# A change to a kernel

A Trainium2 kernel in raw Bass. Each change is traced through the code before it is run; then its result is given, and at the end why.

## The inputs

From the reference program:

~~~python
D_MODEL = 1024
BATCH = 1
SEQ = 256
DEPTH = 2
DEC_BATCH = 8
DEC_SEQ = 1
PAST_LEN = 1024
PAGE_SIZE = 128
N_META = 16
N_EVEN = (DEPTH + 1) // 2
N_ODD = DEPTH // 2
CHUNK = 128
RET_HEADS = 4
RET_DK = 64
RET_DV = 128
S5_WIDTH = 512
S5_GROUP = 16
S5_GROUPS = S5_WIDTH // S5_GROUP
S5_STATE = 64
RWKV_HEAD = 64
RWKV_WIDTH = 512
RWKV_HEADS = RWKV_WIDTH // RWKV_HEAD
LORA_W = 64
LORA_A = 64
LORA_G = 128
RWKV_PROJ = 3 * RWKV_WIDTH + LORA_W + LORA_A + LORA_G
RWKV_GN_EPS = 64e-5
MLA_HEADS = 8
Q_LORA = 384
KV_LORA = 256
QK_NOPE = 64
QK_ROPE = 32
V_HEAD = 64
MLA_WIDTH = MLA_HEADS * V_HEAD
MLA_SCALE = (QK_NOPE + QK_ROPE) ** -0.5
ROPE_THETA = 10000.0
N_EGROUPS = 4
E_PER_GROUP = 4
N_EXPERTS = N_EGROUPS * E_PER_GROUP
FINE_TOPK = 2
D_EXPERT = 256
DN_ALPHA = (2 * DEPTH) ** 0.25
DN_BETA = (8 * DEPTH) ** -0.25
EVEN_IN = 2 * RET_HEADS * RET_DK + 2 * RET_HEADS * RET_DV + S5_WIDTH
EVEN_OUT = RET_HEADS * RET_DV + S5_WIDTH
ODD_OUT = RWKV_WIDTH + MLA_WIDTH
~~~

The reference program's inputs, by name, type and shape:

~~~text
x_prompt: float32 [1, 256, 1024]
x_sample: float32 [8, 1, 1024]
state_ret: float32 [1, 8, 4, 64, 128]
state_s5_re: float32 [1, 8, 32, 64]
state_s5_im: float32 [1, 8, 32, 64]
state_wkv: float32 [1, 8, 8, 64, 64]
state_shift: float32 [1, 8, 1792]
cache_kv: float32 [80, 1, 128, 256]
cache_krope: float32 [80, 1, 128, 32]
page_table: int32 [8, 8]
meta_tokens: float32 [16, 1024]
ev_w_in: float32 [1, 1024, 2048]
ret_gn_g: float32 [1, 512]
ret_gn_b: float32 [1, 512]
s5_a_re: float32 [1, 32, 64]
s5_a_im: float32 [1, 32, 64]
s5_log_dt: float32 [1, 32]
s5_b_re: float32 [1, 32, 64, 16]
s5_b_im: float32 [1, 32, 64, 16]
s5_c_re: float32 [1, 32, 16, 64]
s5_c_im: float32 [1, 32, 16, 64]
s5_d: float32 [1, 512]
s5_w_glu: float32 [1, 512, 512]
s5_b_glu: float32 [1, 512]
ev_w_out: float32 [1, 1024, 1024]
od_w_in: float32 [1, 1024, 2464]
rwkv_mu: float32 [1, 1792]
rwkv_w0: float32 [1, 512]
rwkv_w2: float32 [1, 64, 512]
rwkv_a0: float32 [1, 512]
rwkv_a2: float32 [1, 64, 512]
rwkv_g2: float32 [1, 128, 512]
rwkv_k_k: float32 [1, 512]
rwkv_k_a: float32 [1, 512]
rwkv_r_k: float32 [1, 8, 64]
rwkv_gn_g: float32 [1, 512]
rwkv_gn_b: float32 [1, 512]
mla_q_norm: float32 [1, 384]
mla_w_qb: float32 [1, 384, 768]
mla_kv_norm: float32 [1, 256]
mla_w_uk: float32 [1, 256, 8, 64]
mla_w_uv: float32 [1, 256, 8, 64]
od_w_out: float32 [1, 1024, 1024]
ln1_g: float32 [2, 1024]
ln1_b: float32 [2, 1024]
ln2_g: float32 [2, 1024]
ln2_b: float32 [2, 1024]
moe_w_coarse: float32 [2, 1024, 4]
moe_b_coarse: float32 [2, 4]
moe_w_fine: float32 [2, 4, 1024, 4]
moe_b_fine: float32 [2, 4, 4]
moe_w_gate: float32 [2, 16, 1024, 256]
moe_w_up: float32 [2, 16, 1024, 256]
moe_w_down: float32 [2, 16, 256, 1024]
~~~

## The kernel

This version passes the check below. Parts that the changes do not touch are left out, as marked.

~~~python
import itertools
import math
from contextlib import ExitStack
import numpy as np
import concourse.bass as bass
from concourse import mybir
F32 = mybir.dt.float32
I32 = mybir.dt.int32
ALU = mybir.AluOpType
ACT = mybir.ActivationFunctionType
AX = mybir.AxisListType
P = 128
D = 1024
KD = D // P
NM, SEQ, NB = 16, 256, 8
NPR = NM + SEQ
NT = NPR + NB
# ... lines 18 to 23 left out
ALPHA = 4.0 ** 0.25
RH, RDK, RDV = 4, 64, 128
SG_N, SC_N, SP_N = 32, 16, 64
GP = SG_N // 2
# ... lines 28 to 42 left out
CAP = 64
NQ = NE // 2
BIG = 1.0e30
CONSTS = [("ident", P), ("ones", P), ("blk", P), ("id64", 64), ("perm64", P), ("perm32", P),
          ("cosd", NT), ("sind", NT), ("cosr", NT), ("sinr", NT),
# ... lines 48 to 54 stand in the diff
    COFF[_n] = (_o, _w)
    _o += _w
NCONST = _o
def const_table():
    c = {n: np.zeros((P, w), np.float64) for n, w in CONSTS}
    i = np.arange(P)
    c["ident"] = np.eye(P)
    c["ones"][:] = 1.0
    c["id64"] = (i[:, None] % 64 == np.arange(64)[None, :]).astype(float)
# ... lines 64 to 70 left out
    pos = np.concatenate([np.arange(NPR), np.full(NB, PAST)]).astype(np.float32)
    for d, names in ((64, ("cosd", "sind")), (32, ("cosr", "sinr"))):
        inv = (10000.0 ** (-np.arange(0, d, 2, dtype=np.float32) / np.float32(d))).astype(np.float32)
        ang = (pos[None, :] * inv[:, None]).astype(np.float32)[i % (d // 2)]
        c[names[0]], c[names[1]] = np.cos(ang.astype(np.float64)), np.sin(ang.astype(np.float64))
    logg = np.log1p(-np.exp2(-5.0 - np.arange(RH)))
    x = np.arange(NPR)
    diff = x[None, :] - i[:, None]
    c["retmask"] = np.concatenate([np.where(diff >= 0, np.exp(logg[h] * np.maximum(diff, 0)), 0.0) for h in range(RH)], 1)
    c["kdec"] = np.stack([np.exp(logg[h] * np.maximum(NPR - 1 - (128 * t + i), 0)) for t in range(3) for h in range(RH)], 1)
    h_of = (i // 4) % RH
    c["gam"] = np.exp(logg[h_of])[:, None]
    c["selbh"] = ((i[:, None] // 4 // RH == np.arange(RH * NB)[None, :] % NB) &
                  (h_of[:, None] == np.arange(RH * NB)[None, :] // NB)).astype(float)
# ... lines 85 to 87 left out
    ca, cb = a % WC, np.arange(WC)[None, :]
    c["strictT"] = (ca < cb).astype(float)
    c["m2T"] = ((ca // 2 == cb // 2) & (ca < cb)).astype(float)
    c["m2N"] = ((ca // 2 == cb // 2) & (cb < ca)).astype(float)
    c["id32"] = (ca == cb).astype(float)
    for s in (2, 4, 8, 16):
        c[f"off{s}"] = ((ca // (2 * s) == cb // (2 * s)) & (ca // s > cb // s)).astype(float)
    c["scan"] = np.broadcast_to((x % WC != 0).astype(float), (P, NPR))
    c["causal"] = np.where(b <= a, 0.0, -BIG)
    c["curmask"] = np.where(i[:, None] // 32 + 4 * (np.arange(2 * NB)[None, :] // NB) == np.arange(2 * NB)[None, :] % NB, 0.0, -BIG)
    c["rank"] = np.broadcast_to(np.array([4.0, 3.0, 2.0, 1.0]), (P, 4))
    c["eps"] = np.broadcast_to(np.array([1e-5, 64e-5, 1e-6, 0.0]), (P, 4))
    c["before"] = (a < b).astype(float)
# ... lines 101 to 106 stand in the diff
        ("rwkv_a0", 4), ("rwkv_k_k", 4), ("rwkv_k_a", 4), ("rwkv_r_k", 4), ("rwkv_gn_g", 4), ("rwkv_gn_b", 4),
        ("mla_q_norm", 3), ("mla_kv_norm", 2), ("ln1_g", 16), ("ln1_b", 16), ("ln2_g", 16), ("ln2_b", 16)]
VOFF = {}
_o = 0
for _n, _w in VECS:
    VOFF[_n] = _o
    _o += _w
NVEC = _o
NSLOT = 6
SLOTF = 2048
EV_ORDER = [6, 7, 0, 1, 2, 3, 4, 5]
S_EV, S_GLU, S_EVO = 0, 8, 9
S_MOE = [13, 78]
NEXTRA = 3
S_OD = 61
S_QB, S_UKV, S_ODO = 71, 73, 74
# ... lines 123 to 128 left out
    def claim(self):
        if not (isinstance(self.n, int) and self.n < self.deep):
            self.eng.wait_ge(self.free, self.n - (self.deep - 1))
        return self._next()
    def take(self):
        self.eng.wait_ge(self.full, self.n + 1)
        return self._next()
# ... lines 136 to 142 left out
    def mark(self, ins, sem):
        ins.then_inc(sem, 1)
        self.n[sem.name] = self.n.get(sem.name, 0) + 1
    def do(self, ins, sem=None):
        sem = self.own if sem is None else sem
        self.mark(ins, sem)
        self.eng.wait_ge(sem, self.n[sem.name])
# ... lines 150 to 165 left out
HOME = slot_homes()
BEFORE = {n: max((m for m in range(n) if HOME[m] == HOME[n]), default=None) for n in HOME}
def program(nc, a, outs):
    sems = {}
    with ExitStack() as ctx:
        def sb(name, shape, dt=F32):
            return ctx.enter_context(nc.sbuf_tensor(name, shape, dt))
        def sem(name):
            return ctx.enter_context(nc.semaphore(name))
        def ev(name):
            if name not in sems:
                sems[name] = sem(name)
            return sems[name]
# ... lines 179 to 183 left out
        XT = sb("x_fm", [P, KD, NT])
        RES = sb("residual", [P, KD, NT])
        SLOT = sb("weight_slots", [P, NSLOT, SLOTF])
        S = sb("scratch", [P, SCRATCH])
# ... lines 188 to 193 left out
        v_full, v_free, a_full, a_free = sem("v_full"), sem("v_free"), sem("a_full"), sem("a_free")
        w_in = [sem(f"w_in{i}") for i in range(NSLOT + NEXTRA)]
        dve_step, act_step, pool_step = sem("dve_step"), sem("act_step"), sem("pool_step")
        def dram(name, shape):
            return nc.dram_tensor(name, shape, F32, kind="Internal").ap()
        u_dram = dram("u_tok_dram", [NT, 512])
        srow_dram = dram("srow_dram", [NB, 1024])
        def cst(name):
            o, w = COFF[name]
            return CST[:, o:o + w]
# ... lines 204 to 206 left out
        def part(o, *dims):
            n = int(np.prod(dims))
            assert o + n <= SCRATCH, (o, dims)
            v = S[:, o:o + n]
            if len(dims) == 1:
                return v
            names = "abcd"[:len(dims)]
            return v.rearrange("p (" + " ".join(names) + ") -> p " + " ".join(names), **dict(zip(names[1:], dims[1:])))
        def slot_view(n, k, c, o=0):
            i = HOME[n]
            v = SLOT[:, i, o:o + k * c] if i < NSLOT else part(EXTRA + SLOTF * (i - NSLOT), SLOTF)[:, o:o + k * c]
            return v.rearrange("p (k c) -> p k c", k=k)
        def resv(o, *dims):
            v = RES[:, :, :].rearrange("p k t -> p (k t)")[:, o:o + int(np.prod(dims))]
            if len(dims) == 1:
                return v
            names = "abcd"[:len(dims)]
            return v.rearrange("p (" + " ".join(names) + ") -> p " + " ".join(names), **dict(zip(names[1:], dims[1:])))
        ident = cst("ident")
        eps = {1e-5: cst("eps")[:, 0:1], 64e-5: cst("eps")[:, 1:2], 1e-6: cst("eps")[:, 2:3]}
        QK, GATE, VF, UF = (part(o, 4, NT) for o in (M_QK, M_GATE, M_VF, M_UF))
        XTOK, VROW = part(M_R4, 3, D), part(M_R4 + 3072, P)
        UTOK = part(M_R4, 3, 512)
        BI = part(M_R1, 2, GP, CL, SC_N)
        UC = part(M_R4, CL, 512)
        TP = part(M_R2, 2, GP, CL, SC_N)
        BIT = part(M_R2, 2, GP, P)
        TD = part(M_R3, 2, GP, CL + 1, SC_N)
# ... lines 235 to 237 left out
        CP = part(M_R5, 2, GP, CL + 1, SC_N)
        UG = resv(0, SG_N, UCOL)
        UCQ = part(M_INJ, 2, 8, CL, SC_N)
        INJ = part(M_INJ, 2, GP, UCOL)
        HS = part(M_HS, 2, GP, HCOL)
        BRAW, CN = part(M_HS, 2, GP, SC_N), part(M_HS + 512, 2, 2, P)
        PW = part(M_PW, 2, CL + 1, GP)
        SV = part(M_SV, 4, GP)
        BB, CTT = part(M_BB, 2, GP, SC_N), part(M_BB + 512, 2, GP, SC_N)
        ROWS = resv(0, 15, P)
        A_RE, A_IM, LDT = ROWS[0:GP, 0, :], ROWS[0:GP, 1, :], ROWS[0:GP, 2, 0:2]
# ... lines 249 to 252 left out
        SROW = part(M_R4 + 3072, D)
# ... lines 254 to 258 left out
        HF = part(M_BB, 2, NB, GP)
        HFP = part(M_BB + 256, 2, GP)
        QT = -(-NCH // 4)
        PX = resv(SG_N * UCOL, 2, QT, GP)
        TX = part(M_R1, 2, 2, GP, QT)
# ... lines 264 to 271 left out
        DSP = part(7360, 3, NE, CAP)
        DSPT = part(10432, NQ, NT)
        YG = part(12672, NQ, D)
        DSPW = part(20864, 3, NE, CAP)
        XW, XSIL, XHB = part(12672, 3, SLOTF), part(18816, 2, NT), part(19376, 2, NT)
        XCT, XC, XROW = part(19936, NT), part(20216, 3, NE), part(20264, NT)
# ... lines 278 to 285 stand in the diff
            (XTOK[:, 1, :], a["x_prompt"][0, P - NM:2 * P - NM, :]),
            (XTOK[0:NM, 2, :], a["x_prompt"][0, 2 * P - NM:SEQ, :]),
            (XTOK[NM:NM + NB, 2, :], a["x_sample"].rearrange("b s d -> (b s) d")),
            (ident, a["consts"][:, 0:P]),
        ]
        const_load = (CST[:, P:NCONST], a["consts"][:, P:NCONST])
        def rows_of(name):
            v = a[name]
            if len(v.shape) == 3:
# ... lines 295 to 297 left out
        s5_loads = [
            (A_RE, a["s5_a_re"][0].rearrange("(g two) s -> g (two s)", two=2)),
            (A_IM, a["s5_a_im"][0].rearrange("(g two) s -> g (two s)", two=2)),
            (LDT, a["s5_log_dt"].rearrange("l (g two) -> (l g) two", two=2)),
# ... lines 302 to 317 left out
        for j, s in enumerate(EV_ORDER):
            fills[S_EV + j] = [(slot_view(S_EV + j, KD, 256), a["ev_w_in"][0].rearrange("(k p) c -> p k c", p=P)[:, :, 256 * s:256 * s + 256])]
        w9 = slot_view(S_OD + OD_ORDER.index(9), KD, 256)
# ... lines 321 to 324 left out
        fills[S_GLU] = [(slot_view(S_GLU, 4, 512), a["s5_w_glu"][0].rearrange("(k p) c -> p k c", p=P))]
        for j in range(4):
            fills[S_EVO + j] = [(slot_view(S_EVO + j, KD, 256), a["ev_w_out"][0].rearrange("(k p) c -> p k c", p=P)[:, :, 256 * j:256 * j + 256])]
        for l in range(2):
            for e in range(NE):
                n = S_MOE[l] + 6 * (e // 2) + e % 2
                fills[n] = [(slot_view(n, KD, DE), a["moe_w_gate"][l, e].rearrange("(p k) c -> p k c", p=P))]
                fills[n + 2] = [(slot_view(n + 2, KD, DE), a["moe_w_up"][l, e].rearrange("(p k) c -> p k c", p=P))]
                fills[n + 4] = [(slot_view(n + 4, 2, D), a["moe_w_down"][l, e].rearrange("(k p) c -> p k c", p=P))]
        for i, j in enumerate(OD_ORDER):
            fills[S_OD + i] = od9 if j == 9 else [(slot_view(S_OD + i, KD, 256), odw[:, :, 256 * j:256 * j + 256])]
        for j in range(2):
            fills[S_QB + j] = [(slot_view(S_QB + j, 3, 384), a["mla_w_qb"][0].rearrange("(k p) c -> p k c", p=P)[:, :, 384 * j:384 * j + 384])]
        fills[S_UKV] = [(slot_view(S_UKV, 2, 512), a["mla_w_uk"][0].rearrange("(k p) h n -> p k (h n)", p=P)),
                        (slot_view(S_UKV, 2, 512, 1024), a["mla_w_uv"][0].rearrange("(k p) h n -> p k (h n)", p=P))]
        for j in range(4):
            fills[S_ODO + j] = [(slot_view(S_ODO + j, KD, 256), a["od_w_out"][0].rearrange("(k p) c -> p k c", p=P)[:, :, 256 * j:256 * j + 256])]
        def landed(n):
            return sum(16 * len(fills[m]) for m in range(n + 1) if HOME[m] == HOME[n])
# ... lines 344 to 346 left out
        slot_done = {}
        mark = {}
        def bc(v, shape, at):
            return v.unsqueeze(at).to_broadcast(shape)
# ... lines 351 to 870 left out
                ins = dve.tensor_tensor_scan(CS[:, m, 0:NPR], cst("scan"), SW[:, m, 0:NPR], 0.0, ALU.mult, ALU.add)
# ... lines 872 to 1067 left out
        def odd_act(act, A, s, empty, std, moe):
            def mixed(m):
                b = A.take()
                act.activation(PR[:, m, :], b[:, 0:NT], ACT.Copy)
                act.activation(XM[:, m, :], b[:, 0:NT], ACT.Identity, scale=OMU[:, m:m + 1]).then_inc(a_free, 1)
# ... lines 1073 to 1092 left out
            for m in range(4):
                act.activation(K2[:, m, :], AS[:, m, :], ACT.Identity, scale=vec("rwkv_k_a", m), bias=KAB[:, m:m + 1]).then_inc(ev("k2_scaled"), 1)
# ... lines 1095 to 1109 left out
            act.activation(ATF[:, :, 0:NPR], ATF[:, :, 0:NPR], ACT.Exp, scale=-DECAY).then_inc(ev("exps"), 1)
            act.activation(KLF[:, :, 0:NPR], KLF[:, :, 0:NPR], ACT.Exp, scale=DECAY).then_inc(ev("exps"), 1)
            act.activation(RTF[:, :, 0:NPR], CS[:, :, 0:NPR], ACT.Exp, scale=-DECAY).then_inc(ev("exps"), 1)
            act.activation(KTF[:, :, 0:NPR], CS[:, :, 0:NPR], ACT.Exp, scale=DECAY).then_inc(ev("exps"), 1)
            act.activation(PL[:, :, 0:8], CS[:, :, WC - 1:8 * WC:WC], ACT.Exp, scale=-DECAY)
            act.activation(PL[:, :, 8], CS[:, :, NPR - 1], ACT.Exp, scale=-DECAY).then_inc(ev("exps"), 1)
            act.activation(SMP[:, 1], SW[:, :, NPR:NT], ACT.Exp, scale=-DECAY).then_inc(ev("exps"), 1)
# ... lines 1117 to 1129 left out
            def queries(h):
# ... lines 1131 to 1133 left out
                act.activation(QS8[64:128, h // 2, :], b[64:128, NPR:NT], ACT.Identity, scale=SCALE).then_inc(w_free, 1)
# ... lines 1135 to 1138 left out
            def rotary_rows():
                for h in range(MH):
                    if h % 4 == 0:
                        act.wait_ge(ev("qr_sum"), h // 4 + 1)
                    act.activation(Q96[64:96, h, :], QRF[32 * (h % 4):32 * (h % 4) + 32, h // 4, :], ACT.Identity, scale=SCALE).then_inc(ev("q_rope"), 1)
# ... lines 1144 to 1148 left out
            def exps(h):
# ... lines 1150 to 1156 left out
                act.nop().then_inc(w_free, 2)
# ... lines 1158 to 1166 left out
            def beside(tt, k=None):
# ... lines 1168 to 1207 left out
                elif k == 9:
# ... lines 1209 to 1211 left out
                    act.activation(K96[64:96], bc(KRR[64:96], [32, MH, NT], 1), ACT.Copy).then_inc(ev("k96_rope"), 1)
# ... lines 1213 to 1245 left out
            def sample_exps(g):
                act.wait_ge(ev("ss_ready"), g + 1)
                for part_, at in ((SCS[g], 2), (SCUR[:, g, :], 3)):
                    act.activation(part_, part_, ACT.Exp, bias=STS[:, g, 0:1], accum_out=STS[:, g, at:at + 1]).then_inc(ev("ps_exp"), 1)
# ... lines 1250 to 1259 left out
        def odd_pool(pool, s):
            def sum_start(l):
                pool.wait_ge(ev("ln_done"), KD * (2 * l + 1))
                pool.tensor_scalar(RES[:, :, :], XT[:, :, :], ALPHA, None, ALU.mult).then_inc(ev("sum_start"), 1)
            def weights_of(l, g):
# ... lines 1265 to 1267 left out
                for t in range(3):
                    pool.tensor_tensor(DSPW[:, t, e, :], DSP[:, t, e, :], bc(COMB[:, t, e], [P, EG, CAP], 2), ALU.mult).then_inc(ev("dspw_ready"), 1)
# ... lines 1270 to 1289 left out
            pool.wait_ge(*slot_done[S_MOE[0] + 3 * NE - 1])
            for dst, src in od_loads:
                pool.dma_start(dst, src).then_inc(ev("od_in"), 16)
# ... lines 1293 to 1381 left out
        def _(pe):
            V, A = Ring(pe, VB, v_full, v_free), Ring(pe, AB, a_full, a_free)
            H, G = Ring(pe, HB2, h_full, h_free), Ring(pe, GB2, g_full, g_free)
            def close(ring, ins, name=None):
                ins.then_inc(ring.full, 1)
                if name:
                    mark[name] = (ring.free, ring.n)
            def until(name):
                pe.wait_ge(*mark[name])
            def slot(n):
                pe.wait_ge(w_in[HOME[n]], landed(n))
# ... lines 1393 to 1522 left out
            for j in range(2):
                ins = pe.transpose(b[0:GP, P * (2 + j):P * (3 + j)], HFP[:, j, :], ident)
            close(V, ins, "h_rows")
            until("rope3")
            for h in range(2):
                b = V.claim()
                for m in range(4):
                    src = QK if h == 0 else VF
                    ins = pe.transpose(b[:NB, P * m:P * m + P], src[:, m, NPR:NT], ident)
# ... lines 1532 to 1575 left out
            close(V, pe.matmul(b[:, 0:RH * NB], PARTO, cst("selbh"), start=True, stop=True), "o_smp")
            def fm_sums(src, kmat, tiles, together, name, ready, ring=V):
                if ready:
                    pe.wait_ge(ev(ready), fm_sums.n.setdefault(ready, 0) + 1)
                    fm_sums.n[ready] += 1
                for m in range(tiles):
                    if m == 0 or not together:
                        b = ring.claim()
                    ins = pe.matmul(b[:, 0:NT], kmat, src[:, m, :], start=(m == 0 or not together), stop=(m == tiles - 1 or not together))
# ... lines 1585 to 1601 stand in the diff
            fm_sums(OSQ, cst("ones"), 4, False, "hn_var", "hn_sq", A)
            def over_capacity_pe(l):
                pe.wait_ge(ev("over_known"), l + 1)
                over = pe.value_load(OVER[0:1, l:l + 1], min_val=0, max_val=1)
                with pe.If(over > 0):
# ... lines 1607 to 1612 left out
                    with pe.Fori(0, NE) as e:
                        pe.wait_ge(ev(f"x_w{l}"), e * 48 + 48)
                        pe.wait_ge(ev(f"x_row{l}"), e + 1)
                        for f in range(2):
                            for bank, j in ((4, 0), (0, 1)):
                                w = XW[:, j, :].rearrange("p (k c) -> p k c", k=KD)
                                for k in range(KD):
                                    pe.matmul(banks[bank + f][:, 0:NT], w[:, k, P * f:P * f + P], XT[:, k, :], start=(k == 0), stop=(k == KD - 1))
                        pe.matmul(banks[6][:, 0:NT], cst("ones")[0:NE, :], XROW[0:NE, :], start=True, stop=True).then_inc(ev(f"x_full{l}"), 1)
# ... lines 1622 to 1628 left out
            def out_and_moe(l, s_out):
                mixr, mixs = ((MIXR, MIXS), (MIXR1, MIXS1))[l]
                out0 = V.n
                halves = ((mixs, 4), (mixr, 0)) if l == 0 else ((mixr, 0), (mixs, 4))
                held = []
                def out_half(b, j, m2, which):
                    w = slot_view(s_out + j, KD, 256)
                    src, k0 = halves[which]
                    for k in range(4):
                        ins = pe.matmul(b[:, 0:NT], w[:, k0 + k, P * m2:P * m2 + P], src[:, k, :], start=(which == 0 and k == 0), stop=(which == 1 and k == 3))
                    return ins
                pe.wait_ge(ev("mix_ready"), 2 * l + 1)
                for j in range(2):
                    slot(s_out + j)
# ... lines 1643 to 1662 stand in the diff
                    pe.wait_ge(ev("ln_done"), KD * 2 * l + k + 1)
                    g, w0 = 32 * (k % 4), 20 * (KD * l + k)
                    ins = pe.matmul(b[g:g + 32, 0:NT], RWF[:, w0:w0 + 32], XT[:, k, :], start=(k < 4), stop=(k >= 4))
                close(V, ins, f"lg{l}")
                def x_turned(t):
                    c0, r = TT[t]
                    for h in range(2):
                        b = A.claim()
                        for i in range(4):
                            ins = pe.transpose(b[:r, P * i:P * i + P], XT[:, 4 * h + i, c0:c0 + r], ident)
# ... lines 1673 to 1676 left out
                for t, (c0, r) in enumerate(TT):
                    ins = pe.matmul(b[:r, 32 * t:32 * t + 20], LG4[:, c0:c0 + r], cst("sum4"), start=True, stop=True)
# ... lines 1679 to 1684 left out
                for t, (c0, r) in enumerate(TT):
                    for u in range(t):
                        pe.matmul(b[:, NE * t:NE * t + NE], cst("ones"), one(u), start=(u == 0), stop=False)
                    pe.matmul(b[:, NE * t:NE * t + NE], cst("before32" if t == 2 else "before")[:r, :], one(t), start=(t == 0), stop=True)
                for t, (c0, r) in enumerate(TT):
                    ins = pe.matmul(b[:, 3 * NE:4 * NE], cst("ones")[:r, :], one(t), start=(t == 0), stop=(t == 2))
# ... lines 1691 to 1695 left out
                def pack(q, half):
# ... lines 1697 to 1704 left out
                    for c, b in enumerate(xg[q]):
                        for t in range(2):
                            ins = pe.matmul(b[:, f], XTM[:, t, 4 * half + c, :], slots(t, slice(0, P)), start=False, stop=(t == 1))
                        if half == 1:
                            ins.then_inc(v_full, 1)
                    mark[f"xg{l}"] = (v_free, V.n)
                def rows_of_slots(q0, q1):
                    pe.wait_ge(ev("dispatch_ready"), NG * l + (q1 - 1) // 2 + 1)
                    b = V.claim()
                    for q in range(q0, q1):
                        for t, (c0, r) in enumerate(TT):
                            ins = pe.matmul(b[:, q:q + 1], DSP[:r, t, 2 * q:2 * q + 2, :].rearrange("p e c -> p (e c)"), cst("tokens")[:r, t:t + 1],
# ... lines 1717 to 1725 left out
                def gate_or_up(q, ring, n, name):
                    w = [slot_view(n + j, KD, DE) for j in range(2)]
                    b = ring.claim()
                    for k in range(KD):
                        for j in range(2):
                            if k == 0:
                                slot(n + j)
                            ins = pe.matmul(b[CAP * j:CAP * j + CAP, 0:DE], XG[:, q % 2, k, CAP * j:CAP * j + CAP], w[j][:, k, :], start=(k == 0), stop=(k == KD - 1))
# ... lines 1734 to 1748 left out
                def down(q):
                    n = s0 + 6 * q + 4
                    w = [slot_view(n + j, 2, D) for j in range(2)]
                    until(f"ht{l}")
                    for h in range(2):
                        b = G.claim()
                        for f in range(2):
                            for j in range(2):
                                if h == f == 0:
                                    slot(n + j)
                                ins = pe.matmul(b[CAP * j:CAP * j + CAP, :], HT[:, q % 2, f, CAP * j:CAP * j + CAP], w[j][:, f, 512 * h:512 * h + 512], start=(f == 0), stop=(f == 1))
# ... lines 1760 to 1762 left out
                def together(q0, q1, m0=0, m1=KD, name=None):
                    if q1 < NQ:
                        pe.wait_ge(*mark[f"dspt{l}_{q1 - 1}"])
                    for m in range(m0, m1):
# ... lines 1767 to 1798 left out
                ln_sums(2 * l + 1, moe0)
            out_and_moe(0, S_EVO)
            odd_pe(pe, V, A, close, until, slot, used, to_fm, project, fm_sums, out_and_moe)
        @block.vector
        def _(dve):
            V, H = Ring(dve, VB, v_full, v_free), Ring(dve, HB2, h_full, h_free)
            s = Steps(dve, dve_step)
            def until(name):
                dve.wait_ge(*mark[name])
            def empty(dst, width=None, rows=P):
                b = V.take()
                src = b[:rows, 0:width or int(np.prod(dst.shape[1:]))]
                s.do(dve.tensor_copy(dst, src if len(dst.shape) == 2 else src.rearrange("p (a b) -> p a b", a=dst.shape[1])), v_free)
            def mul(o, x, y):
                return dve.tensor_tensor(o, x, y, ALU.mult)
            def add(o, x, y):
                return dve.tensor_tensor(o, x, y, ALU.add)
            def sub(o, x, y):
                return dve.tensor_tensor(o, x, y, ALU.subtract)
            for k in range(KD):
                empty(XT[:, k, :])
# ... lines 1820 to 1826 stand in the diff
            s.do(mul(v2(t1), v2(aim), dt))
            MAGIC = 12582912.0
            s.do(dve.tensor_scalar(t2, t1, 1.0 / (2 * math.pi), None, ALU.mult))
            s.do(dve.tensor_scalar(t2, t2, MAGIC, None, ALU.add))
            s.do(dve.tensor_scalar(t2, t2, -MAGIC, None, ALU.add))
            c1, c2 = 6.28125, 0.0019350051879882812
            for c in (c1, c2, 2 * math.pi - c1 - c2):
                s.do(dve.scalar_tensor_tensor(t1, t2, -c, t1, ALU.mult, ALU.add))
            PI = 3.1415925
            s.do(dve.tensor_scalar(t2, t1, math.pi / 2, None, ALU.add))
            s.do(dve.tensor_scalar(t3, t2, PI, -2 * math.pi, ALU.is_gt, ALU.mult))
# ... lines 1838 to 1844 stand in the diff
            s.do(mul(t1, aim, aim))
            s.do(add(t0, t0, t1))
            s.do(dve.reciprocal(t4, t0))
            s.do(dve.tensor_scalar(t3, abr, -1.0, None, ALU.add))
            s.do(mul(t0, t3, are))
# ... lines 1850 to 1854 left out
            s.do(sub(t0, t0, t1))
            s.do(mul(fi, t0, t4), ev("s5_rows"))
            b = V.take()
            s.do(dve.tensor_copy(SV.rearrange("p j g -> p (j g)"), b[:, 0:4 * GP]), v_free)
            b = V.take()
            s.do(dve.tensor_copy(CTT.rearrange("p j g c -> p (j g c)"), b[:, 0:512]), v_free)
            empty(VC[:, 0:NVEC])
            for t, (c0, r) in enumerate(TT):
                empty(UTOK[:r, t, :], 512, r)
# ... lines 1864 to 1867 left out
            def cmul(ore, oim, xr, xi, yr, yi, last=None, q1=q1, q2=q2):
                n, sh = int(np.prod(xr.shape[1:])), xr.shape
# ... lines 1870 to 1877 left out
                s.do(sub(ore, w1, w2))
# ... lines 1879 to 1881 left out
            for lo, n in ((1, 1), (1, 2), (1, 4)):
                step = [bc(PW[:, j, n, :], [P, n, GP], 1) for j in range(2)]
                cmul(PW[:, 0, n + 1:2 * n + 1, :], PW[:, 1, n + 1:2 * n + 1, :], PW[:, 0, 1:n + 1, :], PW[:, 1, 1:n + 1, :], *step)
            dve.wait_ge(ev("s5_in"), 16 * (len(s5_loads) - 7))
            fb = [bc(SV[:, 2 + j, :], [P, GP, SC_N], 2) for j in range(2)]
            cmul(BB[:, 0], BB[:, 1], BRAW[:, 0], BRAW[:, 1], *fb)
            shb = [P, GP, CL, SC_N]
# ... lines 1889 to 1891 left out
            for o, op in enumerate((ALU.subtract, ALU.add)):
                s.mark(mul(TP[:, 0], bb[0], powers(o)), dve_step)
                s.do(mul(TP[:, 1], bb[1], powers(1 - o)))
                s.do(dve.tensor_tensor(BI[:, o], TP[:, 0], TP[:, 1], op), ev("bi_ready") if o == 1 else None)
            sh = [P, GP, CL + 1, SC_N]
            cc = [bc(CTT[:, j], sh, 2) for j in range(2)]
            pw = [bc(PW[:, j].rearrange("p l g -> p g l"), sh, 3) for j in range(2)]
# ... lines 1899 to 1901 left out
            s.do(sub(CP[:, 0], w1, w2))
            s.do(mul(w1, cc[0], pw[1]))
            s.do(mul(w2, cc[1], pw[0]))
            s.do(dve.scalar_tensor_tensor(CP[:, 1], w1, -1.0, w2, ALU.mult, ALU.subtract), ev("cp_ready"))
# ... lines 1906 to 1908 left out
            while n < QT:
                m = min(n, QT - n)
                step = [bc(PX[:, j, n - 1, :], [P, m, GP], 1) for j in range(2)]
# ... lines 1912 to 1937 left out
            for q in range(1, 4):
# ... lines 1939 to 1943 left out
                for dst, px, t1, t2 in fixes:
                    for j, t in enumerate((t1, t2)):
                        m = mid[j].unsqueeze(1) if len(px.shape) == 3 else mid[j].unsqueeze(1).unsqueeze(3)
                        s.mark(mul(t, px, m.to_broadcast(list(px.shape))), dve_step)
                    dve.wait_ge(dve_step, s.n[dve_step.name])
                    s.do(add(dst, dst, t1))
                    s.mark(sub(dst[:, 0], dst[:, 0], t2[:, 1]), dve_step)
                    s.do(add(dst[:, 1], dst[:, 1], t2[:, 0]))
            h0 = [HS[:, j, :, NCH:HCOL].rearrange("p g b -> p b g") for j in range(2)]
            ab = [bc(SV[:, j, :], [P, NB, GP], 1) for j in range(2)]
# ... lines 1954 to 1956 left out
            for m in range(4):
                scale = RDK ** -0.5 if m < 2 else 1.0
                b = V.take()
                s.do(dve.scalar_tensor_tensor(rt2, b[:, 0:NT], scale, cst("sind"), ALU.mult, ALU.mult))
                s.do(dve.scalar_tensor_tensor(rt1, QK[:, m, :], scale, cst("cosd"), ALU.mult, ALU.mult))
# ... lines 1962 to 1964 left out
            s.do(dve.tensor_copy(HROW[0:GP, 2:4, :], b[0:GP, 256:512].rearrange("p (j f) -> p j f", j=2)), v_free)
            for h in range(2):
                empty(SROW[:NB, 512 * h:512 * h + 512], 512, NB)
            for t, (c0, r) in enumerate(TT):
                empty(KTOK[:r, t, :], 256, r)
            kd = cst("kdec").rearrange("p (t h) -> p t h", t=3)
            for t, (c0, r) in enumerate(PT):
                ins = mul(KDT[:r, t, :].rearrange("p (h d) -> p h d", h=RH), KTOK[:r, t, :].rearrange("p (h d) -> p h d", h=RH),
                          bc(kd[:r, t, :], [r, RH, RDK], 2))
                s.do(ins, ev("kdec_ready") if t == 2 else None)
            for m in range(4):
                b = V.take()
                chunks = b[:, 0:CL * HCOL].rearrange("p (t x) -> p x t", x=HCOL)
                s.mark(dve.scalar_tensor_tensor(YF[:, m, 0:NPR].rearrange("p (x t) -> p x t", t=CL), UF[:, m, 0:NPR].rearrange("p (x t) -> p x t", t=CL),
                                                vec("s5_d", m), chunks[:, 0:NCH, :], ALU.mult, ALU.add), dve_step)
                s.do(dve.scalar_tensor_tensor(YF[:, m, NPR:NT], UF[:, m, NPR:NT], vec("s5_d", m), b[:, NCH:HCOL], ALU.mult, ALU.add), v_free)
            for t, (c0, r) in enumerate(TT):
                empty(VTOK[:r, t, :], 512, r)
            msk = cst("retmask").rearrange("p (h x) -> p h x", h=RH)
# ... lines 1984 to 1990 left out
            s.do(dve.tensor_reduce(PARTO, TOUT.rearrange("p d v -> p v d"), AX.X, ALU.add), ev("parto_ready"))
# ... lines 1992 to 1995 left out
            def centre(x, sq, n):
                for m in range(4):
                    b = V.take()
                    s.do(dve.scalar_tensor_tensor(x[:, m, :], b[:, 0:NT], -1.0 / n, x[:, m, :], ALU.mult, ALU.add), v_free)
                s.do(mul(sq, x, x), ev("hn_sq"))
            def scale(x, sd, g, bias, out, last):
                until(last)
                s.do(dve.reciprocal(sd, sd))
                s.do(mul(x, x, sd))
                for m in range(4):
                    s.do(dve.tensor_scalar(out[:, m, :], x[:, m, :], vec(g, m), vec(bias, m), ALU.mult, ALU.add))
            until("o_fm")
            centre(OT, OSQ, RDV)
# ... lines 2009 to 2028 stand in the diff
                b = V.take()
                s.do(dve.tensor_copy(LG4, b[:, 0:NT]), v_free)
                b = V.take()
                for t, (c0, r) in enumerate(TT):
                    s.do(add(LG[:r, t, :], b[:r, 32 * t:32 * t + 20], RB[:r, l, :]), v_free if t == 2 else None)
                R = [RT[:, i, :, 0:4] for i in range(10)]
                r1 = [RT[:, i, :, 8:9] for i in range(10)]
                rank = bc(cst("rank"), [P, 3, 4], 1)
                b4 = lambda v: v.to_broadcast([P, 3, 4])
                def first_max(x, onehot, mx, tmp, tmp1, sem=None):
                    s.do(dve.tensor_reduce(mx, x, AX.X, ALU.max))
                    s.do(dve.tensor_tensor(tmp, x, b4(mx), ALU.is_equal))
                    s.do(mul(tmp, tmp, rank))
                    s.do(dve.tensor_reduce(tmp1, tmp, AX.X, ALU.max))
# ... lines 2043 to 2047 left out
                s.do(sub(R[2], lc, b4(r1[0])), ev("lc_shift"))
                s.do(mul(g4(w16), g4(LG[:, :, 4:20]), bc(R[0], [P, 3, 4, 4], 3)))
                s.do(dve.tensor_reduce(R[3], w16.rearrange("p t (g e) -> p t e g", g=4), AX.X, ALU.add))
                first_max(R[3], R[4], r1[3], R[1], r1[1])
                s.do(dve.scalar_tensor_tensor(R[5], R[4], -BIG, R[3], ALU.mult, ALU.add))
                first_max(R[5], R[6], r1[4], R[1], r1[1])
                s.do(add(R[7], R[4], R[6]))
                s.mark(mul(g4(PICK)[:, 0:2], bc(R[0][:, 0:2], [P, 2, 4, 4], 3), bc(R[7][:, 0:2], [P, 2, 4, 4], 2)), dve_step)
                r = TT[2][1]
                s.do(mul(g4(PICK)[:r, 2], bc(R[0][:r, 2], [r, 4, 4], 2), bc(R[7][:r, 2], [r, 4, 4], 1)), ev("pick_ready"))
                dve.wait_ge(dve_step, s.n[dve_step.name])
                s.do(sub(r1[5], r1[4], r1[3]), ev("lf_diff"))
                dve.wait_ge(ev("pick_spread"), 3 * l + 3)
                b = V.take()
                s.do(dve.scalar_tensor_tensor(PLACE, b[:, 0:3 * NE].rearrange("p (t e) -> p t e", t=3), 1.0, PICK, ALU.add, ALU.mult))
                s.do(dve.tensor_copy(CNT, b[:, 3 * NE:4 * NE]), v_free)
                def dispatch(g):
                    e = slice(EG * g, EG * g + EG)
                    for t in range(3):
                        ins = dve.tensor_tensor(DSP[:, t, e, :], bc(cst("iota"), [P, EG, CAP], 1), bc(PLACE[:, t, e], [P, EG, CAP], 2), ALU.is_equal)
# ... lines 2068 to 2071 left out
                def packed(q):
                    if q == 0:
                        for c in range(4):
                            empty(XG[:, q % 2].rearrange("p (half c) f -> p c half f", c=4)[:, c], 2 * P)
                    else:
                        for half in range(2):
                            empty(XG[:, q % 2, 4 * half:4 * half + 4, :].rearrange("p c f -> p (c f)"), 512)
                dispatch(0)
                s.do(dve.tensor_reduce(CNT[:, 0:1], CNT, AX.X, ALU.max))
                s.do(dve.tensor_scalar(OVER[:, l:l + 1], CNT[:, 0:1], CAP + 0.5, None, ALU.is_gt), ev("over_known"))
                dispatch(1)
                dve.wait_ge(ev("lc_exp"), 2 * l + 1)
                s.do(dve.tensor_reduce(r1[2], R[2], AX.X, ALU.add))
                s.do(dve.reciprocal(r1[2], r1[2]))
                dve.wait_ge(ev("lc_exp"), 2 * l + 2)
                s.do(dve.tensor_scalar(r1[6], r1[5], 1.0, None, ALU.add))
                s.do(dve.reciprocal(r1[6], r1[6]))
# ... lines 2089 to 2098 left out
                s.do(mul(g4(COMB), bc(R[0], [P, 3, 4, 4], 3), bc(R[4], [P, 3, 4, 4], 2)), ev("comb_ready"))
                def summed(m0, m1):
                    for m in range(m0, m1):
                        b = V.take()
                        s.do(add(RES[:, m, :], RES[:, m, :], b[:, 0:NT]), v_free)
# ... lines 2104 to 2122 left out
                with dve.If(over > 0):
                    mine = ev(f"x_dve{l}")
                    dve.tensor_scalar(PLACE, PLACE, CAP + 0.5, None, ALU.is_gt).then_inc(mine, 1)
# ... lines 2126 to 2130 left out
                    with dve.Fori(0, NE) as e:
# ... lines 2132 to 2140 left out
                        for m in range(KD):
                            ins = add(RES[:, m, :], RES[:, m, :], banks[m][:, 0:NT])
                        ins.then_inc(mine, 1)
                        dve.wait_ge(mine, e * 2 + 3)
                layer_norm(2 * l + 1)
            dve.wait_ge(ev("stores"), 16 * 6)
            out_and_moe(0)
            odd_dve(dve, V, s, until, empty, mul, add, sub, centre, scale, out_and_moe)
        @block.scalar
        def _(act):
            A, G = Ring(act, AB, a_full, a_free), Ring(act, GB2, g_full, g_free)
            s = Steps(act, act_step)
            for i, (dst, src) in enumerate(s5_loads[:-4]):
                act.dma_start(dst, src).then_inc(ev("s5_ab" if i < 3 else "s5_in"), 16)
            def empty(dst, width, f=ACT.Copy, rows=P, ring=A, **kw):
# ... lines 2156 to 2162 stand in the diff
            act.activation(ROWS[0:GP, 7, :], ROWS[0:GP, 4, :], ACT.Sin).then_inc(ev("sin_ready"), 1)
            act.activation(ROWS[0:GP, 8, :], ROWS[0:GP, 5, :], ACT.Sin).then_inc(ev("sin_ready"), 1)
            for m in range(4):
                empty(UF[:, m, :], NT)
            for m in range(4):
                empty(QK[:, m, :], NT)
            for m in range(2):
                empty(VF[:, m, :], NT)
            act.wait_ge(ev("bi_ready"), 1)
            for j in range(2):
                for g in range(0, GP, 4):
# ... lines 2174 to 2180 left out
            for m in range(2, 4):
                empty(VF[:, m, :], NT)
# ... lines 2183 to 2195 left out
            for m in range(4):
                empty(GATE[:, m, :], NT, ACT.Silu)
            act.wait_ge(ev("consts_in"), 16)
            act.wait_ge(ev("smp_in"), 16)
            s.mark(act.activation(RETS, RETS, ACT.Identity, scale=cst("gam")), act_step)
# ... lines 2201 to 2209 left out
            for m in range(4):
                empty(YF[:, m, :], NT, ACT.Sigmoid, bias=vec("s5_b_glu", m))
            for h in range(RH):
                empty(OT[:, h, 0:NPR], NPR)
            def std(sd, n, e, ring_tiles):
                for m in range(ring_tiles):
# ... lines 2216 to 2233 stand in the diff
                for t, (c0, r) in enumerate(TT):
                    for h in range(2):
                        b = A.take()
                        if t < 2:
                            act.activation(XTM[:r, t, :, 64 * h:64 * h + 64], b[:r, 0:512].rearrange("r (p k) -> r k p", k=KD), ACT.Copy).then_inc(a_free, 1)
# ... lines 2239 to 2244 left out
                act.activation(RT[:, 2, :, 0:4], RT[:, 2, :, 0:4], ACT.Exp).then_inc(ev("lc_exp"), 1)
# ... lines 2246 to 2249 left out
                act.activation(RT[:, 5, :, 8:9], RT[:, 5, :, 8:9], ACT.Exp).then_inc(ev("lc_exp"), 1)
                for q in range(NQ):
                    empty(SIL[:, q % 2, :], DE, ACT.Silu, ring=G)
                    if q > 0:
                        empty(DSPT[:, q - 1, :], NT, ring=G)
                    if q == NQ - 1:
                        empty(DSPT[:, q, :], NT, ring=G)
                    for h in range(2):
                        empty(YG[:, q, 512 * h:512 * h + 512], 512, ring=G)
# ... lines 2259 to 2265 left out
                layer_norm(2 * l + 1, "ln2_g", "ln2_b", l)
            moe(0)
            odd_act(act, A, s, empty, std, moe)
        @block.gpsimd
        def _(pool):
# ... lines 2271 to 2273 left out
            for dst, src in vec_loads:
                pool.dma_start(dst, src).then_inc(ev("vec_in"), 16)
            for dst, src in s5_loads[-4:]:
                pool.dma_start(dst, src).then_inc(ev("h0_in"), 16)
            s.do(pool.memset(RWF[:, 2 * KD * 20:], 0.0))
            pool.wait_ge(w_in[HOME[S_EV + 1]], landed(S_EV + 1))
# ... lines 2280 to 2284 left out
            for dst, src in router_loads:
                pool.dma_start(dst, src).then_inc(ev("router_in"), 16)
# ... lines 2287 to 2297 left out
            s.do(pool.tensor_tensor(TOUT, bc(KS, [P, 16, RDV], 2), bc(VS, [P, 16, RDV], 1), ALU.mult))
            s.do(pool.tensor_tensor(RETS, RETS, TOUT, ALU.add), ev("rets_ready"))
            s.do(pool.tensor_tensor(TOUT, RETS, bc(QS, [P, 16, RDV], 2), ALU.mult), ev("read_out"))
            odd_pool(pool, s)
        @block.sync
        def _(sp):
            out_n = {}
            def store(dst, src, sem="stores"):
                sp.dma_start(dst, src).then_inc(ev(sem), 16)
                out_n[sem] = out_n.get(sem, 0) + 16
            def fill(n):
                if HOME[n] < NSLOT:
                    if BEFORE[n] is not None:
                        sp.wait_ge(*slot_done[BEFORE[n]])
                else:
# ... lines 2313 to 2316 left out
                    else:
                        sp.wait_ge(*slot_done[BEFORE[n]])
                for dst, src in fills[n]:
                    sp.dma_start(dst, src).then_inc(w_in[HOME[n]], 16)
# ... lines 2321 to 2337 left out
            for dst, src in x_loads:
                sp.dma_start(dst, src).then_inc(ev("x_in"), 16)
# ... lines 2340 to 2403 left out
~~~

## The check

Each version is built for the chip and then run in the instruction-level simulator with its race detector on. The run must end, and the outputs must be finite and agree with the reference within bounds. A version can fail by a data race, a semaphore race, a deadlock, NaN or inf, wrong values, a read of memory that it has not written, or a refusal by the build. The simulator fills memory that was never written with NaN and refuses most reads of bytes that still belong to an earlier tile.

## Change 1, to the kernel above

~~~diff
--- before.py
+++ after.py
@@ -48,7 +48,7 @@
           ("retmask", RH * NPR), ("kdec", 3 * RH), ("gam", 1), ("selbh", NB * RH),
           ("inclT", P), ("strictT", WC), ("m2T", WC), ("m2N", WC), ("id32", WC),
           ("off2", WC), ("off4", WC), ("off8", WC), ("off16", WC),
-          ("scan", NPR), ("causal", P), ("curmask", 2 * NB), ("rank", 4), ("eps", 4), ("before", P), ("before32", P), ("iota", CAP), ("tokens", 3), ("sum4", 20)]
+          ("scan", NPR), ("causal", P), ("curmask", 2 * NB), ("rank", 4), ("eps", 4), ("before", P), ("before32", P), ("iota", CAP), ("tokens", 3), ("sum4", 20), ("quarter", 4)]
 COFF = {}
 _o = 0
 for _n, _w in CONSTS:
@@ -101,6 +101,7 @@
     c["before32"] = (a < b % 32).astype(float)
     c["iota"] = np.broadcast_to(np.arange(1, CAP + 1)[None, :].astype(float), (P, CAP))
     c["sum4"] = (i[:, None] % 32 == np.arange(20)[None, :]).astype(float)
+    c["quarter"] = (i[:, None] // 32 == np.arange(4)[None, :]) / 32.0
     c["tokens"] = i[:, None] + 128.0 * np.arange(3)[None, :]
     return np.ascontiguousarray(np.concatenate([c[n] for n, _ in CONSTS], 1).astype(np.float32))
 VECS = [("ret_gn_g", 4), ("ret_gn_b", 4), ("s5_d", 4), ("s5_b_glu", 4), ("rwkv_mu", 14), ("rwkv_w0", 4),
@@ -278,8 +279,10 @@
         ROWOF = ctx.enter_context(nc.sbuf_tensor("row_of_slot", [P, NQ], I32))
         x_dram = dram("x_rows_dram", [NT, D])
         OVER = ctx.enter_context(nc.sbuf_tensor("over_capacity", [P, 2], I32))
-        LSQ, LSD = part(8200, KD, NT), part(10440, NT)
+        LSQ, LSD, LSF = part(8200, KD, NT), part(11000, NT // 4), part(10440, NT)
         LG4 = part(10720, NT)
+        QC = NT // 4
+        WS4, WS1, WSB, MEAN = part(5504, 4, KD), part(5536, KD), part(4480, KD, P), part(5560, NT)
         x_loads = [
             (XTOK[0:NM, 0, :], a["meta_tokens"]),
             (XTOK[NM:P, 0, :], a["x_prompt"][0, 0:P - NM, :]),
@@ -1585,17 +1588,25 @@
                     if m == tiles - 1 or not together:
                         close(ring, ins, name)
             fm_sums.n = {}
+            def square_sums(c, b, m0, m1):
+                for m in range(m0, m1):
+                    pe.wait_ge(ev("ln_sq"), KD * c + m + 1)
+                    for g in range(4):
+                        ins = pe.matmul(b[32 * g:32 * g + 32, 0:QC], cst("ones")[:, 0:32], LSQ[:, m, QC * g:QC * g + QC], start=(m == 0), stop=(m == KD - 1))
+                if m1 == KD:
+                    close(A, ins, "ln_var")
+            def spread_scale(c):
+                pe.wait_ge(ev("ln_scaled"), (KD + 1) * c + 1)
+                b = V.claim()
+                close(V, pe.matmul(b[:, 0:NT], cst("ones"), LSF, start=True, stop=True), "ln_scale")
             def ln_sums(c, free0):
                 b = V.claim()
                 for m in range(KD):
                     pe.wait_ge(v_free, free0 + m + 1)
                     ins = pe.matmul(b[:, 0:NT], cst("ones"), RES[:, m, :], start=(m == 0), stop=(m == KD - 1))
                 close(V, ins, f"ln_mean{c}")
-                b = A.claim()
-                for m in range(KD):
-                    pe.wait_ge(ev("ln_sq"), KD * c + m + 1)
-                    ins = pe.matmul(b[:, 0:NT], cst("ones"), LSQ[:, m, :], start=(m == 0), stop=(m == KD - 1))
-                close(A, ins, "ln_var")
+                square_sums(c, A.claim(), 0, KD)
+                spread_scale(c)
             until("o_fm")
             until("o_smp")
             fm_sums(OT, cst("ones"), 4, False, "hn_mean", None)
@@ -1643,20 +1654,31 @@
                     for m2 in range(2):
                         held.append(V.claim())
                         out_half(held[-1], j, m2, 0)
+                mean = A.claim()
+                for k in range(KD):
+                    pe.matmul(mean[:, 0:NT], cst("ones"), XT[:, k, :], start=(k == 0), stop=False)
                 pe.wait_ge(ev("mix_ready"), 2 * l + 2)
                 for j in range(4):
                     if j >= 2:
                         slot(s_out + j)
                     for m2 in range(2):
+                        if j == 3 and m2 == 1:
+                            pe.wait_ge(ev("col_sums"), l + 1)
+                            for src, k0 in halves:
+                                for k in range(4):
+                                    ins = pe.matmul(mean[:, 0:NT], WSB[:, k0 + k, :], src[:, k, :], start=False, stop=(k0 + k == (3 if l == 0 else 7)))
+                            close(A, ins, f"ln_mean{2 * l}")
                         if j < 2:
                             b = held[2 * j + m2]
                         else:
                             b = V.claim()
                             out_half(b, j, m2, 0)
                         out_half(b, j, m2, 1).then_inc(v_full, 1)
-                    slot_done[s_out + j] = (v_full, out0 + 2 * j + 2)
+                    slot_done[s_out + j] = (v_free, out0 + 2 * j + 2)
                 mark[f"out{l}"] = (v_free, V.n)
-                ln_sums(2 * l, out0)
+                squares = A.claim()
+                square_sums(2 * l, squares, 0, KD)
+                spread_scale(2 * l)
                 pe.wait_ge(ev("router_in"), 16 * len(router_loads))
                 b = V.claim()
                 for k in range(KD):
@@ -1820,7 +1842,7 @@
             dve.wait_ge(ev("s5_ab"), 16 * 3)
             row = [ROWS[0:GP, i, :] for i in range(15)]
             are, aim, _, t0, t1, t2, t3, sn, cs, mag, t4, abr, abi, fr, fi = row
-            dve.wait_ge(ev("dt_ready"), 1)
+            dve.wait_ge(ev("sin_ready"), 1)
             dt = bc(row[2][:, 4:6], [GP, 2, SP_N], 2)
             v2 = lambda r: r.rearrange("p (a b) -> p a b", a=2)
             s.do(mul(v2(t0), v2(are), dt), ev("mag_arg"))
@@ -1838,7 +1860,7 @@
             s.do(add(t2, t2, t3))
             s.do(dve.tensor_scalar(t2, t2, PI, -PI, ALU.min, ALU.max))
             s.do(dve.tensor_scalar(t1, t1, PI, -PI, ALU.min, ALU.max), ev("sin_arg"))
-            dve.wait_ge(ev("sin_ready"), 3)
+            dve.wait_ge(ev("sin_ready"), 4)
             s.do(mul(abr, mag, cs))
             s.do(mul(abi, mag, sn))
             s.do(mul(t0, are, are))
@@ -2009,20 +2031,46 @@
             scale(OT, OSD, "ret_gn_g", "ret_gn_b", OT, "hn_var")
             until("proj7")
             s.do(mul(MIXR, OT, GATE), ev("mix_ready"))
+            def scaled(c):
+                dve.wait_ge(ev("lsd_ready"), c + 1)
+                s.do(dve.reciprocal(LSD, LSD))
+                shape = [P, 4, QC]
+                s.mark(mul(LSF.rearrange("p (g t) -> p g t", g=4), bc(LSD, shape, 1), bc(cst("quarter"), shape, 2)), ev("ln_scaled"))
+                b = V.take()
+                for m in range(KD):
+                    s.mark(mul(RES[:, m, :], RES[:, m, :], b[:, 0:NT]), ev("ln_scaled"))
+                dve.wait_ge(ev("ln_scaled"), (KD + 1) * (c + 1))
+                s.mark(dve.nop(), v_free)
             def layer_norm(c):
                 b = V.take()
                 for m in range(KD):
                     ins = dve.scalar_tensor_tensor(RES[:, m, :], b[:, 0:NT], -1.0 / D, RES[:, m, :], ALU.mult, ALU.add)
                     s.mark(ins, ev("ln_centred") if m < KD - 1 else v_free)
-                dve.wait_ge(ev("lsd_ready"), c + 1)
-                s.do(dve.reciprocal(LSD, LSD))
-                for m in range(KD):
-                    s.mark(mul(RES[:, m, :], RES[:, m, :], LSD), ev("ln_scaled"))
+                scaled(c)
             def out_and_moe(l):
-                for m in range(KD):
+                s_out = (S_EVO, S_ODO)[l]
+                def column_sums(j):
+                    dve.wait_ge(w_in[HOME[s_out + j]], landed(s_out + j))
+                    s.mark(dve.tensor_reduce(WS4[:, j, :], slot_view(s_out + j, KD, 256), AX.X, ALU.add), dve_step)
+                column_sums(0)
+                column_sums(1)
+                for m in range(KD - 1):
+                    if m == 2:
+                        column_sums(2)
+                    if m == 4:
+                        column_sums(3)
+                        dve.wait_ge(dve_step, s.n[dve_step.name])
+                        s.do(dve.tensor_reduce(WS1, WS4.rearrange("p j k -> p k j"), AX.X, ALU.add))
+                        s.do(dve.tensor_scalar(WSB, bc(WS1, [P, KD, P], 2), 1.0 / ALPHA, None, ALU.mult), ev("col_sums"))
                     b = V.take()
                     s.do(dve.scalar_tensor_tensor(RES[:, m, :], XT[:, m, :], ALPHA, b[:, 0:NT], ALU.mult, ALU.add), v_free)
-                layer_norm(2 * l)
+                until(f"ln_mean{2 * l}")
+                for m in range(KD - 1):
+                    s.mark(sub(RES[:, m, :], RES[:, m, :], MEAN), ev("ln_centred"))
+                s.do(dve.scalar_tensor_tensor(RES[:, KD - 1, :], XT[:, KD - 1, :], ALPHA, MEAN, ALU.mult, ALU.subtract))
+                b = V.take()
+                s.do(add(RES[:, KD - 1, :], RES[:, KD - 1, :], b[:, 0:NT]), v_free)
+                scaled(2 * l)
                 s.mark(dve.memset(PICK, 0.0), dve_step)
                 s.do(dve.memset(LG, 0.0))
                 dve.wait_ge(ev("router_in"), 16 * len(router_loads))
@@ -2156,7 +2204,7 @@
                 b = ring.take()
                 return act.activation(dst, b[:rows, 0:width], f, **kw).then_inc(ring.free, 1)
             act.wait_ge(ev("s5_ab"), 16 * 3)
-            act.activation(ROWS[0:GP, 2, 4:6], LDT, ACT.Exp).then_inc(ev("dt_ready"), 1)
+            act.activation(ROWS[0:GP, 2, 4:6], LDT, ACT.Exp).then_inc(ev("sin_ready"), 1)
             act.wait_ge(ev("mag_arg"), 1)
             act.activation(ROWS[0:GP, 9, :], ROWS[0:GP, 3, :], ACT.Exp).then_inc(ev("sin_ready"), 1)
             act.wait_ge(ev("sin_arg"), 1)
@@ -2216,18 +2264,20 @@
                     empty(sd[:, m, :], NT, ACT.Sqrt, scale=1.0 / n, bias=eps[e])
             std(OSD, RDV, 1e-5, 4)
             def layer_norm(c, g, bias, l):
+                if c % 2 == 0:
+                    empty(MEAN, NT, ACT.Identity, scale=ALPHA / D)
                 for m in range(KD):
                     if m < KD - 1:
                         act.wait_ge(ev("ln_centred"), (KD - 1) * c + m + 1)
                     else:
-                        act.wait_ge(*mark[f"ln_mean{c}"])
+                        act.wait_ge(*mark[f"out{l}" if c % 2 == 0 else f"ln_mean{c}"])
                     act.activation(LSQ[:, m, :], RES[:, m, :], ACT.Square).then_inc(ev("ln_sq"), 1)
                 b = A.take()
-                act.activation(LSD, b[:, 0:NT], ACT.Sqrt, scale=1.0 / D, bias=eps[1e-5]).then_inc(ev("lsd_ready"), 1)
+                act.activation(LSD, b[:, 0:QC], ACT.Sqrt, scale=1.0 / D, bias=eps[1e-5]).then_inc(ev("lsd_ready"), 1)
                 act.wait_ge(ev("lsd_ready"), c + 1)
                 act.nop().then_inc(a_free, 1)
                 for m in range(KD):
-                    act.wait_ge(ev("ln_scaled"), KD * c + m + 1)
+                    act.wait_ge(ev("ln_scaled"), (KD + 1) * c + m + 2)
                     act.activation(XT[:, m, :], RES[:, m, :], ACT.Identity, scale=vec(g, KD * l + m), bias=vec(bias, KD * l + m)).then_inc(ev("ln_done"), 1)
             def moe(l):
                 layer_norm(2 * l, "ln1_g", "ln1_b", l)
~~~

### Trace

**1. Hunks in order.**
- Constants: `("quarter", 4)` is appended, 16 bytes per partition.
- Layout: `LSD` shrinks to 70 columns at 11000; `LSF` takes 10440 to 10720. New views are `WSB` 4480 to 5504, `WS4` 5504 to 5536, `WS1` 5536 to 5544 and `MEAN` 5560 to 5840.
- PE helpers: `square_sums` writes four 32-row column tiles, 70 columns each. `spread_scale` adds one V bank per norm.
- PE `out_and_moe`: a mean bank from ring A, a wait on `col_sums`, and `slot_done` moved from `v_full` to `v_free`.
- DVE: `dt_ready` becomes `sin_ready` count 1, and the final count goes from 3 to 4. `scaled` is new, as are column sums and mean subtraction.
- ACT: empties `MEAN`, waits on `out{l}` for the even norm, and expects nine `ln_scaled` per norm.

**2. Do the merged semaphores confuse their waits?** ACT increments `sin_ready` at the dt Exp (1), the magnitude Exp (2) and two Sins (3, 4). The magnitude Exp first waits for `mag_arg`, which DVE produces after its wait for 1. The Sins wait for `sin_arg`. All increments come from one engine, so the wait for 1 can only mean dt and the wait for 4 means everything.

**3. Is the constant right and legal?** `i[:, None] // 32 == arange(4)` gives (128, 4), divided by 32. It is last in `CONSTS`, so older offsets stand and `NCONST` sizes the load. `kdec` and `sind` from the same load are read earlier on DVE.

**4. Variance tiles.** NT = 280, QC = 70. For g = 0 the output is rows 0..31 from LSQ columns 0..69; for g = 3 it is rows 96..127 from columns 210..279. Each tile has `start=(m == 0)`. Does the second tile's start clear the first? The Trainium skill's PSUM page says the bits are cleared per bank and the quadrants written, so four groups in four quadrants are independent. ACT reads `b[:, 0:QC]`, and all 128 rows are written.

**5. Spread.** `LSF[p, g, t] = LSD[p, t] * (p//32 == g)/32`. The ones matmul adds 32 equal rows times 1/32, giving the right scale on every partition. All 280 columns of LSF are written. Both DVE inputs start at partition 0. PE waits `(KD+1)*c + 1`: 1 for c=0, 10 for c=1. DVE marks LSF first, then eight RES products, nine per norm. ACT waits 9c+m+2: for c=0, 2 to 9; for c=1, 11 to 18. These agree.

**6. Ring V counts.** Even norm, PE: eight output banks, the spread bank, then logits. DVE: seven takes, the eighth after the mean, one in `scaled`, then the take for LG4. Odd norm: the mean bank and the spread bank, against one take in `layer_norm` and one in `scaled`. Release in `scaled` is `dve.nop()` with `v_free`. A nop is no completion signal by itself, but `dve.wait_ge(ev("ln_scaled"), (KD + 1) * (c + 1))` stands before it, so all eight readers are finished.

**7. Ring A counts.** PE claims mean, closes it, then claims squares. ACT takes MEAN first, then the variance. At `close(A, ins, "ln_mean…")` no other A claim has intervened, so the mark is the `a_free` count that the MEAN activation supplies. DVE's `until` therefore sees MEAN written.

**8. Mean arithmetic.** PSUM holds sum(x) + (1/ALPHA)·colsum·mix; ACT scales by ALPHA/D, which is the mean of ALPHA·x + W·mix. `WSB[:, k0 + k]` pairs with `src[:, k]` as in `out_half`. For l=0 the halves end at k0+k = 3, for l=1 at 7; `stop` lands on the last matmul in both cases. The last RES tile is XT·ALPHA − MEAN + b, consistent with the others.

**9. Column-sum dependencies.** The reduce takes [P, 8, 256] to [P, 8]. Four partial sums are marked on `dve_step`; `dve.wait_ge(dve_step, ...)` precedes the WS1 reduce, and each following step uses `s.do`. PE waits `col_sums` at l+1.

**10. Can PE and DVE deadlock there?** DVE reaches `col_sums` after taking m = 0..3, whose matmuls PE issues before j=3, m2=1. Weights 2 and 3 must land; PE itself waits for those earlier in its own stream than the mean. DVE's eighth take follows ACT's MEAN, which follows PE's mean close, and PE then issues m=7 without needing DVE's mean. No cycle in the printed lines.

**11. Can a slot be refilled under the new DVE reader?** `slot_done` is `v_free` at out0+2j+2. For j=0 that is m=1, behind column sums 0 and 1 in DVE's FIFO. For j=3 it is m=7, after the `dve_step` wait. The PE matmuls on that slot are also covered, since DVE consumed their banks.

**12. RES hazards.** Subtractions of m = 0..6 carry `ln_centred`, seven per norm, matching `(KD - 1) * c + m + 1`. DVE rereads RES in `scaled` only after `lsd_ready`, which follows all ACT squares, hence all subtractions. For m=7 ACT waits `out{l}`, `v_free` out0+8, the final add. Sound.

**13. Overlaps in scratch.** LSD at 11000 and LSF at 10440 lie inside DSPT (10432 to 12672), as old LSD did. DSPT is written by ACT after its `ln_scaled` waits, which follow DVE's reading of LSD and PE's reading of LSF. For the odd norm the DSPT readers precede `ln_sums` on PE, and DVE has consumed their banks. LG4 starts at 10720 where LSF ends; LSD starts where LG4 ends.

**14. New timing of LSQ and MEAN.** Squares now may start while the m=7 output matmuls still read mix. Does LSQ (8200 to 10440) or MEAN overlap MIXR or MIXS? The mix offsets, and the users of 4480 to 5840 in both layers, are among the left-out lines; no printed view shows a conflict. Likewise any sharing of A banks with other rings in layer 1 is unprinted.

**15. Weighing.** Counts, arithmetic, PSUM groups and releases all close. The riskiest new access is DVE's reading of weight slots, closed by the move of `slot_done` to `v_free`; residual doubt rests on the unprinted scratch layout. The forecast is a pass.

Verdict before the run: it passes the check (chance of passing: 77 in 100).

### Result

The version passed the check.

## Why change 1 passed

A near version failed with a data race:

~~~text
PsumBankConflict: PSUM bank conflict (core 0): PE WRITE(bank2) and the earlier PE WRITE(bank2) both use PSUM bank 2, partitions 0-31, and nothing orders them: the earlier instruction is PE instruction #703 and engine PE is only synchronized with PE instructions through #702. PSUM collision: two Tensor Engine matmuls from different row tiles (stationary operands at SBUF partitions 0 and 32, tiling mode 32x128) write the same PSUM bank quadrant (partitions 0-127 and 0-127) without ordering. The PE array runs different row tiles of one tiling mode concurrently; on trn2 this is NRT error 1004 (PSUM_COLLISION) at 4 or more fp32 columns per matmul and silently wrong sums at 1-2 columns.
[cut]
~~~

From that version to this one (the hunks that bear on the fault; 2 others are left out):

~~~diff
--- before.py
+++ after.py
@@ -49,5 +49,5 @@
           ("inclT", P), ("strictT", WC), ("m2T", WC), ("m2N", WC), ("id32", WC),
           ("off2", WC), ("off4", WC), ("off8", WC), ("off16", WC),
-          ("scan", NPR), ("causal", P), ("curmask", 2 * NB), ("rank", 4), ("eps", 4), ("before", P), ("before32", P), ("iota", CAP), ("tokens", 3), ("sum4", 20)]
+          ("scan", NPR), ("causal", P), ("curmask", 2 * NB), ("rank", 4), ("eps", 4), ("before", P), ("before32", P), ("iota", CAP), ("tokens", 3), ("sum4", 20), ("quarter", 4)]
 COFF = {}
 _o = 0
@@ -97,9 +97,10 @@
     c["curmask"] = np.where(i[:, None] // 32 + 4 * (np.arange(2 * NB)[None, :] // NB) == np.arange(2 * NB)[None, :] % NB, 0.0, -BIG)
     c["rank"] = np.broadcast_to(np.array([4.0, 3.0, 2.0, 1.0]), (P, 4))
-    c["eps"] = np.broadcast_to(np.array([1e-5, 64e-5, 1e-6, 32.0 * 32.0 * 1e-5]), (P, 4))
+    c["eps"] = np.broadcast_to(np.array([1e-5, 64e-5, 1e-6, 0.0]), (P, 4))
     c["before"] = (a < b).astype(float)
     c["before32"] = (a < b % 32).astype(float)
     c["iota"] = np.broadcast_to(np.arange(1, CAP + 1)[None, :].astype(float), (P, CAP))
     c["sum4"] = (i[:, None] % 32 == np.arange(20)[None, :]).astype(float)
+    c["quarter"] = (i[:, None] // 32 == np.arange(4)[None, :]) / 32.0
     c["tokens"] = i[:, None] + 128.0 * np.arange(3)[None, :]
     return np.ascontiguousarray(np.concatenate([c[n] for n, _ in CONSTS], 1).astype(np.float32))
@@ -279,5 +280,5 @@
         x_dram = dram("x_rows_dram", [NT, D])
         OVER = ctx.enter_context(nc.sbuf_tensor("over_capacity", [P, 2], I32))
-        LSQ, LSD = part(8200, KD, NT), part(10440, NT)
+        LSQ, LSD, LSF = part(8200, KD, NT), part(11000, NT // 4), part(10440, NT)
         LG4 = part(10720, NT)
         QC = NT // 4
@@ -1598,7 +1599,5 @@
                 pe.wait_ge(ev("ln_scaled"), (KD + 1) * c + 1)
                 b = V.claim()
-                for g in range(4):
-                    ins = pe.matmul(b[:, QC * g:QC * g + QC], cst("ones")[32 * g:32 * g + 32, :], LSD[32 * g:32 * g + 32, 0:QC], start=True, stop=True)
-                close(V, ins, "ln_scale")
+                close(V, pe.matmul(b[:, 0:NT], cst("ones"), LSF, start=True, stop=True), "ln_scale")
             def ln_sums(c, free0):
                 b = V.claim()
@@ -2035,10 +2034,12 @@
             def scaled(c):
                 dve.wait_ge(ev("lsd_ready"), c + 1)
-                s.mark(dve.reciprocal(LSD[:, 0:QC], LSD[:, 0:QC]), ev("ln_scaled"))
+                s.do(dve.reciprocal(LSD, LSD))
+                shape = [P, 4, QC]
+                s.mark(mul(LSF.rearrange("p (g t) -> p g t", g=4), bc(LSD, shape, 1), bc(cst("quarter"), shape, 2)), ev("ln_scaled"))
                 b = V.take()
                 for m in range(KD):
                     s.mark(mul(RES[:, m, :], RES[:, m, :], b[:, 0:NT]), ev("ln_scaled"))
                 dve.wait_ge(ev("ln_scaled"), (KD + 1) * (c + 1))
-                dve.nop().then_inc(v_free, 1)
+                s.mark(dve.nop(), v_free)
             def layer_norm(c):
                 b = V.take()
~~~

The place most likely to break is the spread of the scale over partitions. The rule, stated by the Trainium skill's PSUM page and repeated in the message, is that matmuls from different row tiles of one tiling mode must not write one bank quadrant without ordering.

The near version looped over `cst("ones")[32 * g:32 * g + 32, :]` and `LSD[32 * g:32 * g + 32, 0:QC]`, so its four matmuls had stationary operands at SBUF partitions 0, 32, 64 and 96. All four wrote partitions 0-127 of one bank. The message names partitions 0 and 32 and bank 2. Disjoint columns did not help, because the collision is per bank and quadrant.

The passing version issues one matmul over all 128 rows, `pe.matmul(b[:, 0:NT], cst("ones"), LSF, ...)`. The selection moves to DVE: `LSF` is `LSD` times `quarter`, which is 1/32 in the matching quarter and 0 elsewhere, so the ones matmul sums 32 × 1/32 of equal rows.

`square_sums` also makes four writes per trip into one bank, but with full-height operands and outputs at `b[32 * g:32 * g + 32, ...]`. These are column tiles in different quadrants, which that page allows.

The near version's `dve.nop().then_inc(v_free, 1)` also bypassed the count kept by `mark`, so later `s.do` waits on `v_free` would ask for too little. What that would cause is not run.

On a chip. No chip run of this version is shown, and a pass in the simulator leaves that open.

The trace in hindsight. Step 5 came closest: it describes "the ones matmul" over the masked `LSF` and gets the arithmetic right, but it never asks whether row tiles share a bank. Step 4 closed the neighbouring risk, the four `square_sums` groups, by quadrant. Step 15 named the weight-slot reads as the riskiest access, so the row-tile hazard went unweighed.

The column ranges, the nine `ln_scaled` per norm and the `v_free` targets recount as written.

Steps 13 and 14 rested partly on left-out lines, namely the mix offsets and the other users of that scratch. The pass settles that doubt for the simulator's race detector.

To carry over. When a change has several matmuls write one PSUM bank, check the start partition of each stationary operand and the tiling mode as well as the output columns: different row tiles of one tiling mode may not write one bank quadrant unordered, while column tiles in different quadrants may.
